# A change to a kernel

A Trainium2 kernel in Tile for eight cores. Each change is traced through the code before it is run; then its result is given, and at the end why.

## The inputs

From the reference program:

~~~python
D_MODEL = 1024
BATCH = 1
SEQ = 1024
DEPTH = 2
CTX_LEN = 256
GRID_W = 64
N_MIXERS = 2
EPS = 1e-6
N_MOD = 6
POOL_WINDOWS = (2, 4, 8, 16)
POOL_GROUPS = 4
POOL_GROUP_DIM = D_MODEL // POOL_GROUPS
MLSTM_HEADS = 8
MLSTM_V_DIM = D_MODEL // MLSTM_HEADS
MLSTM_QK_DIM = MLSTM_V_DIM // 2
MLSTM_QK_WIDTH = MLSTM_HEADS * MLSTM_QK_DIM
MLSTM_V_WIDTH = MLSTM_HEADS * MLSTM_V_DIM
MLSTM_IN_WIDTH = 2 * MLSTM_QK_WIDTH + 2 * MLSTM_V_WIDTH + 4 * MLSTM_HEADS
MLSTM_CHUNK = 64
D_FF = ((8 * D_MODEL // 3 + 255) // 256) * 256
CONV_K = 3
N_POOL_LAYERS = (DEPTH + 1) // 2
N_MLSTM_LAYERS = DEPTH // 2
kernel_name = 'hybrid_pool_mlstm_dit_block'
_drawn_inputs = setup_float32
def setup_float32(seed: int = 0) -> dict:
    key = jax.random.key(0)
    ks = jax.random.split(key, 20)
    nrm = jax.random.normal
    f32 = jnp.float32
    b_gate = jnp.concatenate([0.1 * nrm(ks[10], (N_MLSTM_LAYERS, 2 * MLSTM_HEADS), f32),
                              3.0 + 0.5 * nrm(ks[11], (N_MLSTM_LAYERS, 2 * MLSTM_HEADS), f32)], axis=-1)
    return {
        'x': nrm(ks[0], (BATCH, SEQ, D_MODEL), f32),
        'c': nrm(ks[1], (BATCH, D_MODEL), f32),
        'ctx': nrm(ks[2], (BATCH, CTX_LEN, D_MODEL), f32),
        'c_ctx': nrm(ks[3], (D_MODEL,), f32),
        'mod_w': nrm(ks[4], (DEPTH, D_MODEL, N_MOD * D_MODEL), f32) * D_MODEL ** -0.5,
        'mod_b': 0.02 * nrm(ks[5], (DEPTH, N_MOD * D_MODEL), f32),
        'norm_g': 1.0 + 0.05 * nrm(ks[6], (DEPTH, 4, D_MODEL), f32),
        'pool_w': nrm(ks[7], (N_POOL_LAYERS, POOL_GROUPS, POOL_GROUP_DIM, POOL_GROUP_DIM), f32) * POOL_GROUP_DIM ** -0.5,
        'pool_scale': 1.0 + 0.05 * nrm(ks[8], (N_POOL_LAYERS, D_MODEL), f32),
        'mlstm_w_in': nrm(ks[9], (N_MLSTM_LAYERS, D_MODEL, MLSTM_IN_WIDTH), f32) * D_MODEL ** -0.5,
        'mlstm_b_gate': b_gate,
        'mlstm_conv_w': nrm(ks[12], (N_MLSTM_LAYERS, CONV_K, CONV_K, 1, 2 * MLSTM_QK_WIDTH), f32) / CONV_K,
        'mlstm_conv_b': 0.02 * nrm(ks[13], (N_MLSTM_LAYERS, 2 * MLSTM_QK_WIDTH), f32),
        'mlstm_w_out': nrm(ks[14], (N_MLSTM_LAYERS, MLSTM_V_WIDTH, D_MODEL), f32) * MLSTM_V_WIDTH ** -0.5,
        'ffn_w_in': nrm(ks[15], (DEPTH, D_MODEL, 2 * D_FF), f32) * D_MODEL ** -0.5,
        'ffn_conv_w': nrm(ks[16], (DEPTH, CONV_K, CONV_K, 1, D_FF), f32) / CONV_K,
        'ffn_conv_b': 0.02 * nrm(ks[17], (DEPTH, D_FF), f32),
        'ffn_w_out': nrm(ks[18], (DEPTH, D_FF, D_MODEL), f32) * D_FF ** -0.5,
    }
def setup_float32(seed=0):
    import zlib
    import numpy as np
    out = dict(_drawn_inputs(seed))
    spreads = {}
    factors = {'ctx': 2.817, 'mlstm_conv_b': 5.006, 'ffn_conv_b': 5.22}
    for name, (base, spread) in spreads.items():
        noise = np.random.default_rng([zlib.crc32(name.encode()), seed]).standard_normal(out[name].shape)
        drawn = base * np.exp(spread * noise) if base else spread * noise
        out[name] = jnp.asarray(drawn.astype(out[name].dtype))
    for name, factor in factors.items():
        out[name] = (out[name] * factor).astype(out[name].dtype)
    return out
def setup_inputs():
    return {k: jnp.asarray(v).astype(jnp.bfloat16) for k, v in setup_float32(0).items()}
~~~

## The kernel

This version passes the check below. Parts that the changes do not touch are left out, as marked.

~~~python
import contextlib
import numpy as np
from concourse import mybir
import concourse.bass as bass
from concourse.replica_groups import get_cc_xor_peer_info
bf16 = mybir.dt.bfloat16
f32 = mybir.dt.float32
AF = mybir.ActivationFunctionType
ALU = mybir.AluOpType
GROUPS = [list(range(8))]
EPS = 1e-6
FW = (128, 128, 96)
FOFF = (0, 128, 256)
def input_shard_spec():
    s8 = ("core_a", "core_b", "hbm")
    return {
        "x": (None, s8, None),
        "mod_w": (None, None, s8),
        "mod_b": (None, s8),
        "ffn_conv_w": (None, None, None, None, s8),
        "ffn_conv_b": (None, s8),
    }
def _pool_matrix(n, win):
    pos = np.arange(n)
    lo = np.clip(pos - win // 2, 0, n)
    hi = np.clip(pos - win // 2 + win, 0, n)
    m = np.zeros((n, n), np.float32)
    for t in range(n):
        m[lo[t]:hi[t], t] = np.float32(1.0) / np.float32(hi[t] - lo[t])
        m[t, t] -= 1.0
    return m
# ... lines 32 to 70 left out
    trib = np.where(s[:, None] >= s[None, :], -1.0, 0.0)
    cf = np.concatenate([eye, edir, q, trif, trib], 1).astype(np.float32)
    return cb.astype(ml_dtypes.bfloat16), mc.astype(ml_dtypes.bfloat16), cf
def kernel(tc, ins, outs):
    nc = tc.nc
    with contextlib.ExitStack() as st:
        _body(tc, nc, ins, outs, st)
def _body(tc, nc, ins, outs, st):
# ... lines 79 to 82 left out
    ET = mybir.EngineType
    order = [None]
    def manual(*more):
        if order[0] is not None:
            order[0].__exit__(None, None, None)
        order[0] = tc.manual_schedule(engines={ET.PE, ET.Activation, ET.SP, *more})
        order[0].__enter__()
    st.callback(lambda: order[0].__exit__(None, None, None))
    manual()
    def T(shape, dt, name, tag=None):
        return pool.tile(shape, dt, name=name, tag=tag or name)
    def W(shape, dt, name):
        return (work1 if name in ("th", "zz", "sq", "yg", "rsl") else work).tile(shape, dt, name=name, tag=name)
    def PS(name="ps"):
        return psum.tile([128, 512], f32, name=name, tag="bank")
    def after(dma, inst):
        tc.add_manual_dep(
            dma.ins, inst.ins.name,
            mybir.DependencyInfo(mybir.DependencyClass.Sync, mybir.DependencyReason.DATA),
            reason="prefetch order")
    def coll(out, in_, stream=None, **kw):
        with tc.collective(replica_groups=GROUPS, shared_outs=[out], sems=1, stream=stream) as cc:
            (sem,) = cc.sems
            n = cc.remote_dma_broadcast_einops(out, in_, remote_sem=sem, **kw)
            cc.wait_inc(sem, n, acquire=[out])
    def coll_pieces(outs_, ins_, stream, **kw):
        with tc.collective(replica_groups=GROUPS, shared_outs=outs_, sems=len(outs_), stream=stream) as cc:
            n = [cc.remote_dma_broadcast_einops(o, i, remote_sem=sem, **kw)
                 for o, i, sem in zip(outs_, ins_, cc.sems)]
            for o, k, sem in zip(outs_, n, cc.sems):
                cc.wait_inc(sem, k, acquire=[o])
    mm = nc.tensor.matmul
    def warm(n):
        p = PS()
        for i in range(n):
            mm(p[:], lhsT=cb[:, 0:128], rhs=cb[:, 128:640], start=True, stop=True)
    act = nc.scalar.activation
    V = nc.vector
# ... lines 121 to 124 left out
    def table(name):
        nc.scalar.preload_act_table_set(name)
    EXPLN, SILU, EXPTANH = "natural_log_exp_and_others", "silu_and_others", "exp_and_others"
    RSQRT = "abs_reciprocal_sqrt_and_small"
# ... lines 129 to 133 left out
    modw = [T([128, 8, 768], bf16, "modw0", "modw"), None]
# ... lines 135 to 163 left out
    identb = cb[:, 0:128]
# ... lines 165 to 168 left out
    identf = cf[:, 0:128]
# ... lines 170 to 174 left out
    wvog = T([128, 8, 260], bf16, "wvog")
# ... lines 176 to 183 left out
    for g in range(4):
        nc.sync.dma_start(out=bgate[:, g:g + 1],
                          in_=ins["mlstm_b_gate"][0:1, bass.ds(pid + 8 * g, 1)].to_broadcast([128, 1]))
    def load_mlstm(gate):
        ds = [nc.sync.dma_start(out=cb[:, 640:2048], in_=cb_d[:, 640:2048]),
              nc.sync.dma_start(out=cf[:], in_=cf_d[:, :]),
              nc.sync.dma_start(out=wqk[:, :, 0:64], in_=mwi[:, :, bass.ds(pid * 64, 64)]),
              nc.sync.dma_start(out=wqk[:, :, 64:128], in_=mwi[:, :, bass.ds(pid * 64 + 512, 64)]),
              nc.sync.dma_start(out=wvog[:, :, 0:128], in_=mwi[:, :, bass.ds(pid * 128 + 1024, 128)]),
              nc.sync.dma_start(out=wvog[:, :, 132:260], in_=mwi[:, :, bass.ds(pid * 128 + 2048, 128)])]
        for g in range(4):
            nc.sync.dma_start(out=wvog[:, :, 128 + g:129 + g], in_=mwi[:, :, bass.ds(pid + (3072 + 8 * g), 1)])
        for d in ds:
            after(d, gate)
# ... lines 198 to 201 left out
    one1 = T([1, 128], f32, "one1")
# ... lines 203 to 226 left out
    def mod_vectors(l):
        p = PS()
        for i in range(6):
            for k in range(8):
                mm(p[:, 2 * i:2 * i + 2], lhsT=modw[l][:, k, 128 * i:128 * i + 128], rhs=sT[:, k, :],
                   start=(k == 0), stop=(k == 7))
        mv = W([128, 6, 2], f32, "mv")
        V.tensor_tensor(mv[:], p[:, 0:12].rearrange("p (i v) -> p i v", v=2),
                        mbc[:, 6 * l:6 * l + 6].unsqueeze(2).to_broadcast([128, 6, 2]), op=ALU.add)
        coll(mods[l][:].rearrange("p j k v -> p (j k v)").rearrange("p (r f) -> p r f", r=8),
             mv[:].rearrange("p i v -> p (i v)"), stream="mod", repeat="R p f -> S p R f")
# ... lines 238 to 242 left out
    def G(l, j):
        return ng[:, (l * 4 + j) * 8:(l * 4 + j) * 8 + 8]
# ... lines 245 to 247 left out
    def mlstm_consts():
        for tap in range(9):
            nc.gpsimd.tensor_scalar(mdiag[:, tap, :], identb, mcol[:, tap:tap + 1], None, op0=ALU.mult)
        nc.gpsimd.tensor_copy(bg[:], bgate[:])
    fdc = T([128, 3, 3, 128], bf16, "fdc0", "fdc")
    def build_ctx_diag():
        for ft in range(3):
            for dx in range(3):
                nc.gpsimd.tensor_scalar(fdc[0:FW[ft], ft, dx, 0:FW[ft]], identb[0:FW[ft], 0:FW[ft]],
                                        fcw[0:FW[ft], ft, 3 + dx:4 + dx], None, op0=ALU.mult)
    NT = 160
    XT = T([128, 8, NT], f32, "XT")
    def rms_tok(src, n, name):
        junk = W([128, 8, 160], bf16, "sq")[:].rearrange("p k t -> p (k t)")[:, 0:1024]
        ss = T([128, 1], f32, name + "ss")
        act(junk[0:n], src[:], AF.Square, accum_out=ss[0:n])
        act(ss[0:n], ss[0:n], AF.Abs_reciprocal_sqrt, scale=1.0 / 1024, bias=epst[0:n])
        return ss
# ... lines 266 to 271 left out
    DTG = ((0, 1, 2), (3, 4, 5), (6, 7))
    def yview(p, n, nt):
        return p[:, 0:n * nt].rearrange("p (k t) -> p k t", t=nt)
# ... lines 275 to 290 left out
    def gvec(name, l, j, gj, one_plus):
        t = T([128, 8, 2], f32, name)
        gb = G(l, gj).unsqueeze(2).to_broadcast([128, 8, 2])
        if one_plus:
            gs1_inst.append(V.scalar_tensor_tensor(t[:], mods[l][:, j], 1.0, gb, op0=ALU.add, op1=ALU.mult))
        else:
            V.tensor_tensor(t[:], mods[l][:, j], gb, op=ALU.mult)
        return t
# ... lines 299 to 302 left out
    w0 = (nc.sync.dma_start(out=wg[0][:], in_=fwin[0][:, :, bass.ds(pid * 352 + 2816, 352)]),
          nc.sync.dma_start(out=wu[0][:], in_=fwin[0][:, :, bass.ds(pid * 352, 352)]))
# ... lines 305 to 328 left out
    def shift(l, j):
        t = T([128, 8, 2], bf16, "shb%d%d" % (l, j))
        V.tensor_copy(t[:], mods[l][:, j])
        return t
    def ffn_bias(l, sh=None):
        sh = sh or shift(l, 3)
        p = PS()
        for h, w in enumerate((wg[l], wu[l])):
            for ft in range(3):
                for k in range(8):
                    mm(p[0:FW[ft], 2 * (3 * h + ft):2 * (3 * h + ft) + 2], lhsT=w[:, k, FOFF[ft]:FOFF[ft] + FW[ft]],
                       rhs=sh[:, k, :], start=(k == 0), stop=(k == 7))
        t = T([128, 2, 3, 2], f32, "fb%d" % l)
        pv = p[:, 0:12].rearrange("p (h f v) -> p h f v", h=2, f=3)
        def store(copy=V.tensor_copy):
            copy(t[:, :, 0:2], pv[:, :, 0:2])
            copy(t[0:96, :, 2], pv[0:96, :, 2])
        return t, store
# ... lines 347 to 358 left out
    def rstd_from(pss, nt, name):
        r = W([128, nt], bf16, name)
        act(r[:], pss[:, 0:nt], AF.Abs_reciprocal_sqrt, scale=1.0 / 1024, bias=epst[:])
        return r
    PIECES = ((0,), (1,), (2, 3), (4, 5), (6, 7))
    class Chain:
        def __init__(self, br, nt, name, s3w=None, late=False):
            self.late = late
            self.br, self.nt, self.name, self.s3w = br, nt, name, s3w
            self.yb = W([128, 8, nt], bf16, "yg")
            self.sq = W([128, 8, nt], bf16, "sq")
            self.h = T([128, 8, nt], bf16, "h" + name, "us1")
            self.p3, self.p1, self.p2 = PS(), PS(), PS()
        def evac(self, gi, yv):
            dts = DTG[gi]
            n, s = len(dts), slice(dts[0], dts[-1] + 1)
            act(self.sq[:, s, :], yv[:, 0:n, :], AF.Square)
            if gi == 1 and self.late:
                self.yv1 = yv
                return
            if gi == 2 and self.late:
                self.copy(1, self.yv1)
            self.copy(gi, yv)
        def copy(self, gi, yv):
            dts, xgg = DTG[gi], self.br[3]
            n, s = len(dts), slice(dts[0], dts[-1] + 1)
            (V.tensor_copy if gi == 1 and not self.late else nc.scalar.copy)(self.yb[:, s, :], yv[:, 0:n, :])
            V.tensor_tensor(xgg[:, s, :], self.yb[:, s, :], xgg[:, s, :], op=ALU.mult)
            if gi == 0 or (gi == 1 and not self.late):
                self.scale(gi)
        def scale(self, gi):
            dts, ggs = DTG[gi], self.br[1]
            n, s = len(dts), slice(dts[0], dts[-1] + 1)
            for t0, t1, v in ((0, 128, 0), (128, self.nt, 1)):
                if t1 > t0:
                    V.tensor_tensor(self.h[:, s, t0:t1], self.yb[:, s, t0:t1],
                                    ggs[:, s, v:v + 1].to_broadcast([128, n, t1 - t0]), op=ALU.mult)
        def sums(self, gi):
            nt = self.nt
            for dt in DTG[gi]:
                w = onesb[:] if self.s3w is None else self.s3w[:, dt:dt + 1].to_broadcast([128, 128])
                mm(self.p3[:, 0:nt], lhsT=w, rhs=self.sq[:, dt, :], start=(dt == 0), stop=(dt == 7))
        def products(self, gi):
            gg, ggs, ggq, xgg, xgs = self.br
            nt = self.nt
            for dt in DTG[gi]:
                for t0, t1, v in ((0, 128, 0), (128, nt, 1)):
                    if t1 > t0:
                        mm(self.p2[:, t0:t1], lhsT=ggq[:, dt, v:v + 1].to_broadcast([128, 128]),
                           rhs=self.sq[:, dt, t0:t1], start=(dt == 0 and v == 0), stop=(dt == 7 and t1 == nt))
        def cross(self, gi):
            for dt in DTG[gi]:
                mm(self.p1[:, 0:self.nt], lhsT=onesb[:], rhs=self.br[3][:, dt, :], start=(dt == 0), stop=(dt == 7))
        def finish(self, fill):
# ... lines 413 to 427 left out
            def wide(r):
                return r[:].unsqueeze(1).to_broadcast([128, 2, nt])
# ... lines 430 to 440 left out
            hq = [pool.tile([128, 8, len(ks), nt], bf16, name="%s_%d" % (self.name, q), tag="hq%d" % q)
# ... lines 442 to 445 left out
            return [t[:, :, i, :] for t, ks in zip(hq, PIECES) for i in range(len(ks))]
        def update(self, q, add=True):
            gg, nt, yb, s = self.br[0], self.nt, self.yb, slice(2 * q, 2 * q + 2)
            for t0, t1, v in ((0, 128, 0), (128, nt, 1)):
                if t1 > t0:
                    V.tensor_tensor(yb[:, s, t0:t1], yb[:, s, t0:t1], gg[:, s, v:v + 1].to_broadcast([128, 2, t1 - t0]),
                                    op=ALU.mult)
            V.tensor_tensor(yb[:, s, :], yb[:, s, :], self.r1[:].unsqueeze(1).to_broadcast([128, 2, nt]), op=ALU.mult)
            if add:
                V.tensor_tensor(XT[:, s, 0:nt], XT[:, s, 0:nt], yb[:, s, :], op=ALU.add)
    def ffn_mid(l, hq, nt, fb, hooks):
        ctx = nt > 128
        aR = [pool.tile([128, 8, nt], bf16, name="aR%d_%d" % (l, ft), tag="aR%d" % ft) for ft in range(3)]
        aT = [pool.tile([128, 8, nt], bf16, name="aT%d_%d" % (l, ft), tag="aT%d" % ft) for ft in range(3)]
        us = [T([128, 8, nt], bf16, "us%d_%d" % (l, ft), ("cw", "us1", "h")[ft]) for ft in range(3)]
        slc = [None] * 3
        bufs = []
# ... lines 463 to 467 left out
        ACT_TAPS, DVE_TAPS = (1, 4, 7), (0, 2, 3, 5, 6, 8)
# ... lines 469 to 484 left out
        def store_g(ft, pp):
            fw = FW[ft]
            for hh in range(2):
                act(gpx[ft][0:fw, 1 + 8 * hh:9 + 8 * hh, 1:65],
                    pp[hh][0:fw, :].rearrange("p (r t) -> p r t", t=64), AF.Identity, bias=fb[0:fw, 0, ft, 0:1])
            if ctx:
                act(gpc[ft][0:fw, 1:257], pp[2][0:fw, 0:256], AF.Identity, bias=fb[0:fw, 0, ft, 1:2])
        def store_u(ft, pp):
            fw = FW[ft]
            for hh in range(2):
                act(us[ft][0:fw, 4 * hh:4 * hh + 4, 0:128], pp[hh][0:fw, :].rearrange("p (r t) -> p r t", t=128),
                    AF.Identity, bias=fb[0:fw, 1, ft, 0:1])
        def ctx_product(ft, pp):
            fw = FW[ft]
            if ctx:
                V.scalar_tensor_tensor(aT[ft][0:fw, :, 128:160], pp[2][0:fw, 0:256].rearrange("p (r t) -> p r t", t=32),
                                       fb[0:fw, 1, ft, 1:2], slc[ft][0:fw, :].rearrange("p (r t) -> p r t", t=32),
                                       op0=ALU.add, op1=ALU.mult)
        def conv_ctx(ft):
            if not ctx:
                return
            fw = FW[ft]
            pc = PS()
            for dx in range(3):
                mm(pc[0:fw, 0:256], lhsT=fdc[0:fw, ft, dx, 0:fw], rhs=gpc[ft][0:fw, dx:dx + 256],
                   start=(dx == 0), stop=(dx == 2))
            slc[ft] = T([128, 256], bf16, "slc%d" % ft)
            act(slc[ft][0:fw, :], pc[0:fw, 0:256], AF.Silu, bias=fcw[0:fw, ft, 18 + l:19 + l])
        def tap_args(ft, tap):
            fw, dy, dx = FW[ft], tap // 3, tap % 3
            return gpx[ft][0:fw, dy:dy + 16, dx:dx + 64], fcw[0:fw, ft, 9 * l + tap:9 * l + tap + 1]
        def act_taps(ft, which):
            for i in which:
                src, w = tap_args(ft, ACT_TAPS[i])
                act(pa[(3 * ft + i) % 4][0:FW[ft]], src, AF.Identity, scale=w)
        def conv_steps(ft):
            fw = FW[ft]
            a = acc[ft][0:fw]
            def prod(i):
                src, w = tap_args(ft, DVE_TAPS[i])
                V.tensor_scalar(a if i == 0 else pd[i % 3][0:fw], src, w, None, op0=ALU.mult)
            def add(p, sl=slice(0, 16)):
                V.tensor_tensor(a[:, sl], a[:, sl], p[0:fw, sl], op=ALU.add)
            prod(0)
# ... lines 529 to 540 left out
        def run(steps, n=99):
            for _ in range(n):
                next(steps, None)
        def silu(ft):
            fw = FW[ft]
            res = []
            for hh in range(2):
                sl = W([128, 512], bf16, "sl")[0:fw, :]
                act(sl.rearrange("p (r t) -> p r t", t=64), acc[ft][0:fw, 8 * hh:8 * hh + 8, :], AF.Silu,
                    bias=fcw[0:fw, ft, 18 + l:19 + l])
                res.append(sl)
            return res
        def finish(ft, sls):
            fw = FW[ft]
            for hh in range(2):
                rk = slice(4 * hh, 4 * hh + 4)
                V.tensor_tensor(aT[ft][0:fw, rk, 0:128], sls[hh].rearrange("p (r t) -> p r t", t=128),
                                us[ft][0:fw, rk, 0:128], op=ALU.mult)
            coll(aR[ft][0:fw], aT[ft][0:fw], stream="main", rearrange="R p S f -> S p R f")
# ... lines 560 to 567 left out
        c0, c1, c2 = conv_steps(0), conv_steps(1), conv_steps(2)
# ... lines 569 to 601 left out
    def load_wout(l, gate):
        w = pool.tile([128, 8, 3, 1024], bf16, name="wout%d" % l, tag="wout")
        src = ins["ffn_w_out"][l].rearrange("(r f) o -> f r o", f=352)
        for ft in range(3):
            for q in range(4):
                d = nc.sync.dma_start(out=w[0:FW[ft], 2 * q:2 * q + 2, ft, :],
                                      in_=src[FOFF[ft]:FOFF[ft] + FW[ft], 2 * q:2 * q + 2, :])
                if gate is not None:
                    after(d, gate)
        wout[l] = w
# ... lines 612 to 626 left out
        sl = slice(dts[0], dts[-1] + 1)
# ... lines 628 to 643 left out
    def fill0():
        pS = PS()
        for dt in range(8):
            mm(pS[:, 0:NT], lhsT=onesb[:], rhs=sqx[:, dt, :], start=(dt == 0), stop=(dt == 7))
        for ft in range(3):
            mm(pk[0:FW[ft], 32 * ft:32 * ft + 20], lhsT=fcr[:, FOFF[ft]:FOFF[ft] + FW[ft]], rhs=identb[0:20, 0:20],
               start=True, stop=True)
        mm(pk[:, 96:105], lhsT=mcr[:], rhs=identb[0:9, 0:9], start=True, stop=True)
        mm(pk[:, 112:113], lhsT=mcb[:], rhs=half1[:, 0:1], start=True, stop=True)
        fbs.append(ffn_bias(0, sh03))
        return pS
    hq = ch.finish(fill0)
# ... lines 656 to 667 left out
    modw[1] = T([128, 8, 768], bf16, "modw1", "modw")
    def pre0(inst):
        for i in range(2):
            d = nc.sync.dma_start(out=modw[1][:, 4 * i:4 * i + 4, :], in_=mw_d[1][:, 4 * i:4 * i + 4, :])
            after(d, inst)
        load_wout(0, inst)
        load_mlstm(inst)
# ... lines 675 to 684 left out
    def shift_products():
        for vec in range(2):
            for k in range(8):
                mm(pvb[vec][:, 0:260], lhsT=sh[:, k, vec:vec + 1].to_broadcast([128, 128]), rhs=wvog[:, k, :],
                   start=(k == 0), stop=(k == 7))
        for k in range(8):
            mm(pqb[:, 0:2], lhsT=wqk[:, k, :], rhs=sh[:, k, :], start=(k == 0), stop=(k == 7))
    hq = ch.finish(shift_products)
    vb = T([128, 2, 260], f32, "vb")
# ... lines 694 to 701 left out
    wg[1] = T([128, 8, 352], bf16, "wg1", "wg")
    def load_late(gate):
        ds = [nc.sync.dma_start(out=wg[1][:], in_=fwin[1][:, :, bass.ds(pid * 352 + 2816, 352)]),
              nc.sync.dma_start(out=wu[1][:], in_=fwin[1][:, :, bass.ds(pid * 352, 352)])]
        ds += [nc.sync.dma_start(out=mwo[:, 4 * i:4 * i + 4, :],
                                 in_=ins["mlstm_w_out"][0].rearrange("(k p) o -> p k o", p=128)[:, 4 * i:4 * i + 4, :])
               for i in range(2)]
        for d in ds:
            after(d, gate)
        load_wout(1, gate)
    GL = T([128, 256], f32, "GL")
    nc.gpsimd.memset(GL[:], 0.0)
    GLb = T([128, 2, 256], bf16, "GLb")
    trib = T([128, 2, 2, 128], bf16, "trib", "xt")
    for d in range(2):
        for w in range(2):
            nc.gpsimd.tensor_copy(trib[:, d, w, :], tri[d])
    qs = T([128, 2, 1024], bf16, "qs")
    v1 = T([128, 10, 129], bf16, "v1", "cw")
    cmx = T([42, 128], f32, "cmx")
    nc.gpsimd.memset(cmx[:], 0.0)
    ends = T([42, 2], f32, "ends")
    nc.gpsimd.memset(ends[:], 0.0)
    nrl = T([42, 1], f32, "nrl")
    nc.gpsimd.memset(nrl[:], 0.0)
    at = T([128, 128], bf16, "at")
    nc.gpsimd.memset(at[:], 0.0)
    nrb = T([128, 2, 128], bf16, "nrb")
    nc.gpsimd.memset(nrb[:], 0.0)
    mrow = T([1, 64], f32, "mrow")
    nc.gpsimd.memset(mrow[:], 0.0)
    so = T([128, 8, 128], f32, "so", "aR0")
    hctx = T([128, 8, 8, 32], bf16, "hctx", "aR1")
    warm(7)
    manual(ET.DVE)
    V.memset(qs[64:128, 0, :], 0.0)
    V.memset(qs[0:64, 1, :], 0.0)
    V.memset(v1[:, :, 128:129], 1.0)
    pqk = [PS(), PS(), PS()]
    VT = ((2, 3, 4), (5, 6, 7), (8, 9), (0, 1))
    pvt = [PS() for _ in VT]
    for ks in PIECES:
        for k in ks:
            for hh in range(2):
                mm(pqk[hh][:].rearrange("p (r t) -> p r t", t=128), lhsT=wqk[:, k, :],
                   rhs=hq[k][:, 4 * hh:4 * hh + 4, 0:128], start=(k == 0), stop=(k == 7))
            mm(pqk[2][:, 0:256].rearrange("p (r t) -> p r t", t=32), lhsT=wqk[:, k, :],
               rhs=hq[k][:, :, 128:160], start=(k == 0), stop=(k == 7))
            nc.scalar.copy(hctx[:, k], hq[k][:, :, 128:160])
        if ks[-1] % 2:
            ch.update(ks[-1] // 2)
        for p, tiles in zip(pvt, VT):
            for j, i in enumerate(tiles):
                for k in ks:
                    lh = hctx[:, k, 4 * i:4 * i + 4, :].rearrange("p r t -> p (r t)") if i < 2 else hq[k][:, i - 2, 0:128]
                    ginst = mm(p[:, 132 * j:132 * j + 132], lhsT=lh, rhs=wvog[:, k, 0:132],
                               start=(k == 0 and j == 0), stop=(k == 7 and j == len(tiles) - 1))
    load_late(ginst)
    V.tensor_tensor(vb[:, :, 128:132], vb[:, :, 128:132], bg[:].unsqueeze(1).to_broadcast([128, 2, 4]), op=ALU.add)
    gg2 = gvec("gg2_1", 1, 5, 3, False)
    ggs = T([128, 2, 8], bf16, "ggs")
    V.tensor_copy(ggs[:, 0, :], gg2[:, :, 0])
    V.tensor_tensor(ggs[:, 1, :], gg2[:, :, 0], ggs[:, 0, :], op=ALU.subtract)
    NX = 128
    br = branch("_m", gg1, gs2, NX, ("fdc", "aT1"), (range(8),))
    mgx, mgc = gpx[0], gpc[0]
    act(mgc[:, 1:257], pqk[2][:, 0:256], AF.Identity, bias=qb[:, 1:2])
    for hh in range(2):
        act(mgx[:, 1 + 8 * hh:9 + 8 * hh, 1:65], pqk[hh][:].rearrange("p (r t) -> p r t", t=64), AF.Identity,
            bias=qb[:, 0:1])
    def vview(b):
        n = len(VT[b])
        return n, pvt[b][:, 0:132 * n].rearrange("p (j f) -> p j f", f=132), vb[:, 1 if b == 3 else 0]
    gcol = T([128, 10, 4], f32, "gcol")
    for b, tiles in enumerate(VT):
        n, pv, bias = vview(b)
        V.tensor_tensor(gcol[:, tiles[0]:tiles[-1] + 1, :], pv[:, :, 128:132],
                        bias[:, 128:132].unsqueeze(1).to_broadcast([128, n, 4]), op=ALU.add)
    gp = gcol[:].rearrange("p i (w d) -> p w d i", w=2)
    lfr = T([128, 2, 10], f32, "lfr")
# ... lines 782 to 785 left out
    V.scalar_tensor_tensor(lsa[:], lfr[:], -1.0, lfr[:], op0=ALU.mult, op1=ALU.max)
    act(lsa[:], lsa[:], AF.Exp, scale=-1.0)
    act(lsa[:], lsa[:], AF.Ln, bias=1.0)
    table(EXPTANH)
    V.tensor_copy(GL[:, 0:10], gp[:, 0, 0, :])
    V.tensor_copy(GL[:, 32:34], gp[:, 0, 1, 1::-1])
    V.tensor_copy(GL[:, 34:42], gp[:, 0, 1, 9:1:-1])
    V.scalar_tensor_tensor(GL[:, 64:256].rearrange("p (d x) -> p d x", x=96)[:, :, 0:10], lfr[:], 0.0, lsa[:],
                           op0=ALU.min, op1=ALU.subtract)
    V.tensor_copy(GLb[:, 0, :], GL[:])
    V.tensor_tensor(GLb[:, 1, :], GL[:], GLb[:, 0, :], op=ALU.subtract)
    for b, tiles in enumerate(VT):
        n, pv, bias = vview(b)
        V.tensor_tensor(v1[:, tiles[0]:tiles[-1] + 1, 0:128], pv[:, :, 0:128],
                        bias[:, 0:128].unsqueeze(1).to_broadcast([128, n, 128]), op=ALU.add)
    def token_proj(tiles, col, dest, bias):
        p = PS()
        n = len(tiles)
        pv = p[:, 0:128 * n].rearrange("p (c f) -> p c f", c=n)
        for c, i in enumerate(tiles):
            for k in range(8):
                if i < 2:
                    lh = hctx[:, k, 4 * i:4 * i + 4, :].rearrange("p r t -> p (r t)")
                else:
                    lh = hq[k][:, i - 2, 0:128]
                mm(pv[:, c, :], lhsT=lh, rhs=wvog[:, k, col:col + 128], start=(k == 0), stop=(k == 7))
        return lambda: V.tensor_tensor(dest, pv, bias.to_broadcast([128, n, 128]), op=ALU.add)
    def o_proj(tiles):
        return token_proj(tiles, 132, so[:, tiles[0] - 2:tiles[-1] - 1, :], vb[:, 0:1, 132:260])
    qk = T([128, 1280], bf16, "qk", "aT2")
    def conv_qk(out, n, taps, src, mid=None):
        p = PS()
        for j, tap in enumerate(taps):
            if mid is not None and j == 4:
                mid()
            o, s = src(p, tap)
            mm(o, lhsT=mdiag[:, tap, :], rhs=s, start=(j == 0), stop=False)
        mm(p[:, 0:n], lhsT=mcb[:], rhs=half1[:, 0:n], start=False, stop=True)
        th = W([128, 512], f32, "th")
        act(th[:, 0:n], p[:, 0:n], AF.Tanh)
        return lambda: V.scalar_tensor_tensor(out, th[:, 0:n], 1.0, p[:, 0:n], op0=ALU.add, op1=ALU.mult)
    def conv_x(hh, mid=None):
        return conv_qk(qk[:, 256 + 512 * hh:768 + 512 * hh], 512, range(9), lambda p, tap: (
            p[:].rearrange("p (r t) -> p r t", t=64),
            mgx[:, 8 * hh + tap // 3:8 * hh + tap // 3 + 8, tap % 3:tap % 3 + 64]), mid)
    thc = conv_qk(qk[:, 0:256], 256, (3, 4, 5), lambda p, tap: (p[:, 0:256], mgc[:, tap - 3:tap + 253]))
    pA = PS()
    for d in range(2):
        for part in range(2):
            mm(pA[0:42, 0:256], lhsT=GLb[:, part, 64 + 64 * d:106 + 64 * d], rhs=trib[:, d].rearrange("p w t -> p (w t)"),
               start=(d == 0 and part == 0), stop=False)
    for part in range(2):
        mm(pA[0:42, 0:128], lhsT=GLb[:, part, 0:42], rhs=identb, start=False, stop=(part == 1))
    F, B = slice(0, 10), slice(32, 42)
    u = T([42, 128], f32, "u")
    V.tensor_copy(u[:], pA[0:42, 0:128])
    V.tensor_tensor_scan(out=cmx[F, :], data0=u[F, :], data1=u[F, :], initial=-3e38, op0=ALU.max, op1=ALU.max)
    V.tensor_tensor_scan(out=cmx[B, ::-1], data0=u[B, ::-1], data1=u[B, ::-1], initial=-3e38, op0=ALU.max, op1=ALU.max)
    for sl, col in ((F, 127), (B, 0)):
        V.tensor_copy(ends[sl, 0:1], pA[sl, 128 + col:129 + col])
        V.tensor_copy(ends[sl, 1:2], cmx[sl, col:col + 1])
    thc()
    thl = conv_x(0)
    pB = PS()
    for w in range(2):
        mm(pB[0:1, 64 * w:64 * w + 42], lhsT=ends[:, w:w + 1], rhs=identf[0:42, 0:42], start=True, stop=True)
    crow = T([1, 42], f32, "crow")
    V.tensor_copy(crow[:], pB[0:1, 64:106])
    for d in range(2):
        V.tensor_tensor_scan(out=mrow[:, 32 * d + 1:32 * d + 11], data0=crow[:, 32 * d:32 * d + 10],
                             data1=pB[0:1, 32 * d:32 * d + 10], initial=0.0, op0=ALU.max, op1=ALU.subtract)
    thl()
    pC = PS()
    thh = conv_x(1, lambda: mm(pC[0:42, 0:1], lhsT=mrow[:, 0:42], rhs=one1[:, 0:1], start=True, stop=True))
    mp = T([42, 1], f32, "mp")
    V.tensor_copy(mp[:], pC[0:42, 0:1])
    nr = T([42, 128], f32, "nr")
    V.tensor_scalar(nr[:], cmx[:], mp[:], -1.0, op0=ALU.max, op1=ALU.mult)
    V.tensor_copy(nrl[F], nr[F, 127:128])
    V.tensor_copy(nrl[B], nr[B, 0:1])
    emt = T([42, 128], f32, "emt")
    V.tensor_tensor(emt[:], nr[:], pA[0:42, 128:256], op=ALU.add)
    wend = T([42, 128], f32, "wend")
    act(wend[:], u[:], AF.Exp, bias=nrl[:])
    act(emt[:], emt[:], AF.Exp)
    acol = T([42, 1], f32, "acol")
    act(acol[:], nrl[:], AF.Exp, bias=mp[:])
    act(at[0:42, :], nr[:], AF.Exp, bias=mp[:])
    aq = T([42, 10], f32, "aq")
    thh()
    V.tensor_scalar(aq[:], Qsel[0:42, :], acol[:], None, op0=ALU.mult)
    kq = T([128, 1024], bf16, "kq")
    kw = T([128, 2, 10, 64], bf16, "kw")
    def kq_half(hh):
        p = PS()
        mm(p[:], lhsT=swap, rhs=qk[:, 256 + 512 * hh:768 + 512 * hh], start=True, stop=True)
        nc.scalar.copy(kq[:, 512 * hh:512 * hh + 512], p[:])
    def k_turn(lo, hi):
        p = PS()
        for i in range(lo, hi):
            mm(p[:, 64 * (i - lo):64 * (i - lo) + 64], lhsT=qk[64:128, 128 * i:128 * i + 128], rhs=swap[64:128, 0:64],
               start=True, stop=True)
        def weigh(a, b):
            for d in range(2):
                top = 64 + (43 if a > 1 else 33) - a
                wv = tcol[:, 64 + a:64 + b] if d == 0 else tcol[:, top:top - (b - a):-1]
                V.tensor_tensor(kw[:, d, a:b, :], p[:, 64 * (a - lo):64 * (b - lo)].rearrange("p (i k) -> p i k", k=64),
                                wv.unsqueeze(2).to_broadcast([128, b - a, 64]), op=ALU.mult)
        return weigh
    wlo = k_turn(0, 6)
    kq_half(0)
    pD = PS()
    for w, t in enumerate((u, wend, emt)):
        mm(pD[:, 64 * w:64 * w + 42], lhsT=t[:], rhs=identf[0:42, 0:42], start=True, stop=True)
    mm(pD[:, 192:202], lhsT=edir[0:42, :], rhs=aq[:], start=True, stop=True)
    whi = k_turn(6, 10)
    kq_half(1)
    tcol = T([128, 202], f32, "tcol")
    V.tensor_copy(tcol[:, 64:106], pD[:, 64:106])
    wlo(0, 2)
    wlo(2, 6)
    whi(6, 10)
    V.tensor_copy(tcol[:, 192:202], pD[:, 192:202])
    V.tensor_copy(tcol[:, 0:42], pD[:, 0:42])
    V.tensor_copy(tcol[:, 128:170], pD[:, 128:170])
    ast = tcol[:, 192:202]
    V.tensor_copy(nrb[0:42, 0, :], nr[:])
    V.tensor_tensor(nrb[0:42, 1, :], nr[:], nrb[0:42, 0, :], op=ALU.subtract)
    def row(d, c):
        return 2 + c if d == 0 else 41 - c
    dw = T([128, 2, 8, 128], bf16, "dw", "aR2")
    sw = T([128, 2, 8, 128], bf16, "sw", "aT0")
    def dweights(hh, d):
        p = PS()
        mm(p[:].rearrange("p (c t) -> p c t", c=4), lhsT=identb, rhs=masks[d].unsqueeze(1).to_broadcast([128, 4, 128]),
           start=True, stop=False)
        for c4 in range(4):
            rw = row(d, 4 * hh + c4)
            for part in range(2):
                mm(p[:, 128 * c4:128 * c4 + 128], lhsT=identb[:, rw:rw + 1].to_broadcast([128, 128]), rhs=nrb[:, part, :],
                   start=False, stop=(c4 == 3 and part == 1))
        for c4 in range(4):
            c = 4 * hh + c4
            act(dw[:, d, c, :], p[:, 128 * c4:128 * c4 + 128], AF.Exp, bias=tcol[:, row(d, c):row(d, c) + 1])
    def scores(hh):
        p = PS()
        for c4 in range(4):
            c = 4 * hh + c4
            mm(p[:, 128 * c4:128 * c4 + 128], lhsT=kq[0:64, 128 * c:128 * c + 128],
               rhs=qk[0:64, 256 + 128 * c:384 + 128 * c], start=True, stop=True)
        def weigh():
            for d in range(2):
                V.tensor_tensor(sw[:, d, 4 * hh:4 * hh + 4, :], dw[:, d, 4 * hh:4 * hh + 4, :],
                                p[:].rearrange("p (c t) -> p c t", t=128), op=ALU.mult)
        return weigh
    seqb = [1, 0, 9, 8, 7, 6, 5, 4, 3, 2]
    def qscaled(hh):
        p = PS()
        for c in range(4):
            mm(p[:, 128 * c:128 * c + 128], lhsT=E2[:, 128 * (4 * hh + c):128 * (4 * hh + c) + 128], rhs=at[:],
               start=True, stop=True)
        sl = slice(512 * hh, 512 * hh + 512)
        nc.scalar.copy(atb[:, sl], p[:])
        nc.gpsimd.tensor_tensor(qs[0:64, 0, sl], atb[0:64, sl], qk[0:64, 256 + 512 * hh:768 + 512 * hh], op=ALU.mult)
        nc.gpsimd.tensor_tensor(qs[64:128, 1, sl], atb[64:128, sl], kq[64:128, sl], op=ALU.mult)
    Cb = T([128, 8, 129], bf16, "Cb")
    atb = T([128, 1024], bf16, "atb", "us1")
    qscaled(0)
    pst = [PS() for _ in range(3)]
    for j in range(9):
        o = pst[j // 3][:, 129 * (j % 3):129 * (j % 3) + 129]
        mm(o[0:64], lhsT=kw[:, 0, j, :], rhs=v1[:, j, :], start=True, stop=True)
        lastg = mm(o[64:128], lhsT=kw[:, 1, seqb[j], :], rhs=v1[:, seqb[j], :], start=True, stop=True)
    qscaled(1)
    w0 = scores(0)
    dweights(0, 0)
    dweights(0, 1)
    Call = T([128, 8, 129], f32, "Call", "poolw")
    V.tensor_copy(Call[:, 0, :], pst[0][:, 0:129])
    for j in range(1, 9):
        V.scalar_tensor_tensor(Call[:, j % 8, :], Call[:, j - 1, :], ast[:, j:j + 1],
                               pst[j // 3][:, 129 * (j % 3):129 * (j % 3) + 129], op0=ALU.mult, op1=ALU.add)
    nc.scalar.copy(Cb[:, 0:3, :], Call[:, 1:4, :])
    nc.scalar.copy(Cb[:, 3:7, :], Call[:, 4:8, :])
    nc.scalar.copy(Cb[:, 7, :], Call[:, 0, :])
    hsT = T([128, 8, 128], bf16, "hsT", "h")
    hsA = T([128, 8, 128], bf16, "hsA", "kw")
    def outputs(cs):
        res = []
        for c in cs:
            p = PS()
            for d in range(2):
                o = p[:, 129 * d:129 * d + 129]
                mm(o, lhsT=sw[:, d, c, :], rhs=v1[:, 2 + c, :], start=True, stop=False)
                jj = c if d == 0 else 7 - c
                mm(o, lhsT=qs[:, d, 128 * c:128 * c + 128], rhs=Cb[:, jj, :], start=False, stop=True)
            res.append(p)
        return res
    def normalise(cs, ps):
        den = W([128, 4, 2], f32, "den")
        for i in range(4):
            act(den[:, i, :], ps[i][:, 128:258:129], AF.Abs)
        t0 = W([128, 4, 128], f32, "t0")
        for i in range(4):
            nc.scalar.copy(t0[:, i, :], ps[i][:, 0:128])
        return den, t0
    def gate(cs):
        s = slice(cs[0], cs[0] + 4)
        act(so[:, s, :], so[:, s, :], AF.Tanh, scale=0.5)
        nc.gpsimd.tensor_scalar(so[:, s, :], so[:, s, :], 0.5, 0.5, op0=ALU.mult, op1=ALU.add)
    def combine(cs, ps, den, t0):
        for i, c in enumerate(cs):
            V.tensor_tensor(den[:, i, :], den[:, i, :], tcol[:, 130 + c:170 - c:39 - 2 * c], op=ALU.max)
        rec = W([128, 4, 2], f32, "rec")
        V.reciprocal(rec[:], den[:])
        V.tensor_tensor(rec[:, :, 1], rec[:, :, 1], den[:, :, 0], op=ALU.mult)
        hs = hsA[:, cs[0]:cs[0] + 4, :]
        for i in range(4):
            V.scalar_tensor_tensor(t0[:, i, :], ps[i][:, 129:257], rec[:, i, 1:2], t0[:, i, :],
                                   op0=ALU.mult, op1=ALU.add)
        for i, c in enumerate(cs):
            V.scalar_tensor_tensor(hs[:, i, :], t0[:, i, :], rec[:, i, 0:1], so[:, c, :], op0=ALU.mult, op1=ALU.mult)
        return hs
    def turn(cs, hs):
        for h in range(2):
            p2 = PS()
            for i in range(2):
                mm(p2[:, 128 * i:128 * i + 128], lhsT=hs[:, 2 * h + i, :], rhs=identb, start=True, stop=True)
            c0 = cs[2 * h]
            nc.scalar.copy(hsT[:, c0:c0 + 2, :], p2[:, 0:256].rearrange("p (c t) -> p c t", t=128))
    lo, hi = (0, 1, 2, 3), (4, 5, 6, 7)
    olo = o_proj((2, 3, 4, 5))
    w0()
    olo()
    plo = outputs(lo)
    nlo = normalise(lo, plo)
    gate(lo)
    dweights(1, 0)
    dweights(1, 1)
    w1 = scores(1)
    hlo = combine(lo, plo, *nlo)
    ohi = o_proj((6, 7, 8, 9))
    w1()
    ohi()
    pxt = [PS(), PS()]
    def xt_turn(a, b):
        for dt in range(a, b):
            mm(pxt[dt // 4][:, 128 * (dt % 4):128 * (dt % 4) + 128], lhsT=XT[:, dt, 0:128], rhs=identf,
               start=(dt % 4 == 0), stop=False)
    xt_turn(0, 2)
    phi = outputs(hi)
    nhi = normalise(hi, phi)
    gate(hi)
    turn(lo, hlo)
    fb, fb_store = ffn_bias(1)
    xt_turn(2, 6)
    hhi = combine(hi, phi, *nhi)
    fb_store()
    turn(hi, hhi)
    pg = [PS(), PS()]
    for hh in range(2):
        for i in range(4):
            for part in range(2):
                mm(pg[hh][:, 128 * i:128 * i + 128], lhsT=ggs[:, part, 4 * hh + i:4 * hh + i + 1].to_broadcast([128, 128]),
                   rhs=identb, start=(part == 0), stop=(part == 1))
    ggb = T([128, 1024], f32, "ggb", "kq")
    for hh in range(2):
# ... lines 1053 to 1058 left out
    ch = Chain(br, NX, "hq2")
    for gi, dts in enumerate(DTG):
        p = PS()
        v = yview(p, 3, NX)
        for i, dt in enumerate(dts):
            for R in range(8):
                mm(v[:, i, :], lhsT=mwo[:, R, dt * 128:dt * 128 + 128], rhs=hsR[:, R, :], start=(R == 0), stop=(R == 7))
        ch.evac(gi, v)
    hq = ch.finish(lambda: warm(4))
    table(SILU)
    for q in range(4):
        ch.update(q, add=False)
    xtok = T([128, 1024], f32, "xtok", "kw")
    def turn_y(inst):
        for dt in range(8):
            mm(pxt[dt // 4][:, 128 * (dt % 4):128 * (dt % 4) + 128], lhsT=ch.yb[:, dt, :], rhs=identb,
               start=False, stop=(dt % 4 == 3))
    def store_x():
        for hh in range(2):
            nc.scalar.copy(xtok[:, 512 * hh:512 * hh + 512], pxt[hh][:])
# ... lines 1079 to 1083 left out
    COLS = ((0, 512), (512, 256), (768, 256))
# ... lines 1085 to 1087 left out
        for p, (c0, n) in zip(pd, COLS):
# ... lines 1089 to 1094 left out
    for i, (p, (c0, n)) in enumerate(zip(pd, COLS)):
# ... lines 1096 to 1104 left out
        sl = slice(256 * q, 256 * q + 256)
# ... lines 1106 to 1122 left out
    for hh in range(2):
# ... lines 1124 to 1127 left out
~~~

## The check

Each version is built for the chip and then run in the instruction-level simulator with its race detector on. The run must end, and the outputs must be finite and agree with the reference within bounds. A version can fail by a data race, a semaphore race, a deadlock, NaN or inf, wrong values, a read of memory that it has not written, or a refusal by the build. The simulator fills memory that was never written with NaN and refuses most reads of bytes that still belong to an earlier tile. Tile gives a tile its slot at its first write; tiles of one tag take their slots in the order in which the code first writes them, while other ready work may be reordered; a deadlock over slots is found when the kernel is built. The race detector takes semaphore waits and drains, with what follows from them, as order. Queue order serves between TensorE's matmuls and transposes, except in the row-tile case below; on another engine it does not order a compute instruction's write after an earlier compute instruction's read, whatever the distance. It also counts as data races, when nothing orders them, two engines on one PSUM bank and 32-partition quadrant, reads included; two matmuls from different row tiles of one tiling mode into one bank and quadrant; and two Pool instructions in which different Q7 cores both read or both write the same 16 partitions, the cores being counted from each operand's start partition. A wait on an engine's compute instruction covers its earlier compute instructions. Most reads of SBUF or PSUM bytes last written under another tensor's name are refused, padding included.

## Change 1, to the kernel above

~~~diff
--- before.py
+++ after.py
@@ -726,7 +726,7 @@
     nc.gpsimd.memset(nrl[:], 0.0)
     at = T([128, 128], bf16, "at")
     nc.gpsimd.memset(at[:], 0.0)
-    nrb = T([128, 2, 128], bf16, "nrb")
+    nrb = T([128, 4, 128], bf16, "nrb")
     nc.gpsimd.memset(nrb[:], 0.0)
     mrow = T([1, 64], f32, "mrow")
     nc.gpsimd.memset(mrow[:], 0.0)
@@ -794,48 +794,56 @@
                            op0=ALU.min, op1=ALU.subtract)
     V.tensor_copy(GLb[:, 0, :], GL[:])
     V.tensor_tensor(GLb[:, 1, :], GL[:], GLb[:, 0, :], op=ALU.subtract)
-    for b, tiles in enumerate(VT):
+    def store_v(b):
         n, pv, bias = vview(b)
+        tiles = VT[b]
         V.tensor_tensor(v1[:, tiles[0]:tiles[-1] + 1, 0:128], pv[:, :, 0:128],
                         bias[:, 0:128].unsqueeze(1).to_broadcast([128, n, 128]), op=ALU.add)
-    def token_proj(tiles, col, dest, bias):
+    vbo = T([128, 128], bf16, "vbo")
+    V.tensor_copy(vbo[:], vb[:, 0, 132:260])
+    def o_proj(c0):
         p = PS()
-        n = len(tiles)
-        pv = p[:, 0:128 * n].rearrange("p (c f) -> p c f", c=n)
-        for c, i in enumerate(tiles):
-            for k in range(8):
-                if i < 2:
-                    lh = hctx[:, k, 4 * i:4 * i + 4, :].rearrange("p r t -> p (r t)")
-                else:
-                    lh = hq[k][:, i - 2, 0:128]
-                mm(pv[:, c, :], lhsT=lh, rhs=wvog[:, k, col:col + 128], start=(k == 0), stop=(k == 7))
-        return lambda: V.tensor_tensor(dest, pv, bias.to_broadcast([128, n, 128]), op=ALU.add)
-    def o_proj(tiles):
-        return token_proj(tiles, 132, so[:, tiles[0] - 2:tiles[-1] - 1, :], vb[:, 0:1, 132:260])
+        pv = p[:].rearrange("p (c f) -> p c f", c=4)
+        def part(cs, last):
+            for c in cs:
+                for k in range(8):
+                    mm(pv[:, c, :], lhsT=hq[k][:, c0 + c, 0:128], rhs=wvog[:, k, 132:260],
+                       start=(c == 0 and k == 0), stop=False)
+            if last:
+                mm(pv, lhsT=identb, rhs=vbo[:].unsqueeze(1).to_broadcast([128, 4, 128]), start=False, stop=True)
+        def gate():
+            sl = slice(c0, c0 + 4)
+            act(so[:, sl, :], pv, AF.Tanh, scale=0.5)
+            nc.gpsimd.tensor_scalar(so[:, sl, :], so[:, sl, :], 0.5, 0.5, op0=ALU.mult, op1=ALU.add)
+        return part, gate
     qk = T([128, 1280], bf16, "qk", "aT2")
-    def conv_qk(out, n, taps, src, mid=None):
+    def conv_qk(out, n, taps, src, buf, mid=None, at=4):
         p = PS()
         for j, tap in enumerate(taps):
-            if mid is not None and j == 4:
+            if mid is not None and j == at:
                 mid()
             o, s = src(p, tap)
             mm(o, lhsT=mdiag[:, tap, :], rhs=s, start=(j == 0), stop=False)
         mm(p[:, 0:n], lhsT=mcb[:], rhs=half1[:, 0:n], start=False, stop=True)
-        th = W([128, 512], f32, "th")
+        th = W([128, n], f32, buf)
         act(th[:, 0:n], p[:, 0:n], AF.Tanh)
         return lambda: V.scalar_tensor_tensor(out, th[:, 0:n], 1.0, p[:, 0:n], op0=ALU.add, op1=ALU.mult)
-    def conv_x(hh, mid=None):
+    def conv_x(hh, mid, at):
         return conv_qk(qk[:, 256 + 512 * hh:768 + 512 * hh], 512, range(9), lambda p, tap: (
             p[:].rearrange("p (r t) -> p r t", t=64),
-            mgx[:, 8 * hh + tap // 3:8 * hh + tap // 3 + 8, tap % 3:tap % 3 + 64]), mid)
-    thc = conv_qk(qk[:, 0:256], 256, (3, 4, 5), lambda p, tap: (p[:, 0:256], mgc[:, tap - 3:tap + 253]))
-    pA = PS()
-    for d in range(2):
+            mgx[:, 8 * hh + tap // 3:8 * hh + tap // 3 + 8, tap % 3:tap % 3 + 64]), ("yg", "th")[hh], mid, at)
+    thc = conv_qk(qk[:, 0:256], 256, (3, 4, 5), lambda p, tap: (p[:, 0:256], mgc[:, tap - 3:tap + 253]), "sq")
+    pA, pB, pC = PS(), PS(), PS()
+    def decay_sums():
+        for d in range(2):
+            for part in range(2):
+                mm(pA[0:42, 0:256], lhsT=GLb[:, part, 64 + 64 * d:106 + 64 * d],
+                   rhs=trib[:, d].rearrange("p w t -> p (w t)"), start=(d == 0 and part == 0), stop=False)
         for part in range(2):
-            mm(pA[0:42, 0:256], lhsT=GLb[:, part, 64 + 64 * d:106 + 64 * d], rhs=trib[:, d].rearrange("p w t -> p (w t)"),
-               start=(d == 0 and part == 0), stop=False)
-    for part in range(2):
-        mm(pA[0:42, 0:128], lhsT=GLb[:, part, 0:42], rhs=identb, start=False, stop=(part == 1))
+            mm(pA[0:42, 0:128], lhsT=GLb[:, part, 0:42], rhs=identb, start=False, stop=(part == 1))
+    thl = conv_x(0, decay_sums, 6)
+    store_v(0)
+    store_v(1)
     F, B = slice(0, 10), slice(32, 42)
     u = T([42, 128], f32, "u")
     V.tensor_copy(u[:], pA[0:42, 0:128])
@@ -844,19 +852,20 @@
     for sl, col in ((F, 127), (B, 0)):
         V.tensor_copy(ends[sl, 0:1], pA[sl, 128 + col:129 + col])
         V.tensor_copy(ends[sl, 1:2], cmx[sl, col:col + 1])
+    def turn_ends():
+        for w in range(2):
+            mm(pB[0:1, 64 * w:64 * w + 42], lhsT=ends[:, w:w + 1], rhs=identf[0:42, 0:42], start=True, stop=True)
+    thh = conv_x(1, turn_ends, 6)
+    thl()
     thc()
-    thl = conv_x(0)
-    pB = PS()
-    for w in range(2):
-        mm(pB[0:1, 64 * w:64 * w + 42], lhsT=ends[:, w:w + 1], rhs=identf[0:42, 0:42], start=True, stop=True)
     crow = T([1, 42], f32, "crow")
     V.tensor_copy(crow[:], pB[0:1, 64:106])
     for d in range(2):
         V.tensor_tensor_scan(out=mrow[:, 32 * d + 1:32 * d + 11], data0=crow[:, 32 * d:32 * d + 10],
                              data1=pB[0:1, 32 * d:32 * d + 10], initial=0.0, op0=ALU.max, op1=ALU.subtract)
-    thl()
-    pC = PS()
-    thh = conv_x(1, lambda: mm(pC[0:42, 0:1], lhsT=mrow[:, 0:42], rhs=one1[:, 0:1], start=True, stop=True))
+    mm(pC[0:42, 0:1], lhsT=mrow[:, 0:42], rhs=one1[:, 0:1], start=True, stop=True)
+    store_v(2)
+    store_v(3)
     mp = T([42, 1], f32, "mp")
     V.tensor_copy(mp[:], pC[0:42, 0:1])
     nr = T([42, 128], f32, "nr")
@@ -874,6 +883,9 @@
     aq = T([42, 10], f32, "aq")
     thh()
     V.tensor_scalar(aq[:], Qsel[0:42, :], acol[:], None, op0=ALU.mult)
+    for i, t in enumerate((nr, u)):
+        V.tensor_copy(nrb[0:42, 2 * i, :], t[:])
+        V.tensor_tensor(nrb[0:42, 2 * i + 1, :], t[:], nrb[0:42, 2 * i, :], op=ALU.subtract)
     kq = T([128, 1024], bf16, "kq")
     kw = T([128, 2, 10, 64], bf16, "kw")
     def kq_half(hh):
@@ -892,8 +904,10 @@
                 V.tensor_tensor(kw[:, d, a:b, :], p[:, 64 * (a - lo):64 * (b - lo)].rearrange("p (i k) -> p i k", k=64),
                                 wv.unsqueeze(2).to_broadcast([128, b - a, 64]), op=ALU.mult)
         return weigh
+    olo, glo = o_proj(0)
     wlo = k_turn(0, 6)
     kq_half(0)
+    olo((0, 1), False)
     pD = PS()
     for w, t in enumerate((u, wend, emt)):
         mm(pD[:, 64 * w:64 * w + 42], lhsT=t[:], rhs=identf[0:42, 0:42], start=True, stop=True)
@@ -906,11 +920,8 @@
     wlo(2, 6)
     whi(6, 10)
     V.tensor_copy(tcol[:, 192:202], pD[:, 192:202])
-    V.tensor_copy(tcol[:, 0:42], pD[:, 0:42])
     V.tensor_copy(tcol[:, 128:170], pD[:, 128:170])
     ast = tcol[:, 192:202]
-    V.tensor_copy(nrb[0:42, 0, :], nr[:])
-    V.tensor_tensor(nrb[0:42, 1, :], nr[:], nrb[0:42, 0, :], op=ALU.subtract)
     def row(d, c):
         return 2 + c if d == 0 else 41 - c
     dw = T([128, 2, 8, 128], bf16, "dw", "aR2")
@@ -923,10 +934,12 @@
             rw = row(d, 4 * hh + c4)
             for part in range(2):
                 mm(p[:, 128 * c4:128 * c4 + 128], lhsT=identb[:, rw:rw + 1].to_broadcast([128, 128]), rhs=nrb[:, part, :],
-                   start=False, stop=(c4 == 3 and part == 1))
-        for c4 in range(4):
-            c = 4 * hh + c4
-            act(dw[:, d, c, :], p[:, 128 * c4:128 * c4 + 128], AF.Exp, bias=tcol[:, row(d, c):row(d, c) + 1])
+                   start=False, stop=False)
+        sel = identb[:, row(d, 4 * hh):row(d, 4 * hh) + 4] if d == 0 else identb[:, row(d, 4 * hh):row(d, 4 * hh) - 4:-1]
+        for part in range(2):
+            mm(p[:].rearrange("p (c t) -> p c t", c=4), lhsT=nrb[:, 2 + part, :],
+               rhs=sel.unsqueeze(2).to_broadcast([128, 4, 128]), start=False, stop=(part == 1))
+        act(dw[:, d, 4 * hh:4 * hh + 4, :], p[:].rearrange("p (c t) -> p c t", c=4), AF.Exp)
     def scores(hh):
         p = PS()
         for c4 in range(4):
@@ -950,21 +963,28 @@
         nc.gpsimd.tensor_tensor(qs[64:128, 1, sl], atb[64:128, sl], kq[64:128, sl], op=ALU.mult)
     Cb = T([128, 8, 129], bf16, "Cb")
     atb = T([128, 1024], bf16, "atb", "us1")
+    dweights(0, 0)
+    dweights(0, 1)
     qscaled(0)
+    olo((2, 3), True)
+    glo()
     pst = [PS() for _ in range(3)]
     for j in range(9):
         o = pst[j // 3][:, 129 * (j % 3):129 * (j % 3) + 129]
         mm(o[0:64], lhsT=kw[:, 0, j, :], rhs=v1[:, j, :], start=True, stop=True)
-        lastg = mm(o[64:128], lhsT=kw[:, 1, seqb[j], :], rhs=v1[:, seqb[j], :], start=True, stop=True)
+        mm(o[64:128], lhsT=kw[:, 1, seqb[j], :], rhs=v1[:, seqb[j], :], start=True, stop=True)
+    w0 = scores(0)
     qscaled(1)
-    w0 = scores(0)
-    dweights(0, 0)
-    dweights(0, 1)
     Call = T([128, 8, 129], f32, "Call", "poolw")
     V.tensor_copy(Call[:, 0, :], pst[0][:, 0:129])
     for j in range(1, 9):
         V.scalar_tensor_tensor(Call[:, j % 8, :], Call[:, j - 1, :], ast[:, j:j + 1],
                                pst[j // 3][:, 129 * (j % 3):129 * (j % 3) + 129], op0=ALU.mult, op1=ALU.add)
+    dweights(1, 0)
+    dweights(1, 1)
+    w1 = scores(1)
+    ohi, ghi = o_proj(4)
+    ohi(range(4), True)
     nc.scalar.copy(Cb[:, 0:3, :], Call[:, 1:4, :])
     nc.scalar.copy(Cb[:, 3:7, :], Call[:, 4:8, :])
     nc.scalar.copy(Cb[:, 7, :], Call[:, 0, :])
@@ -989,10 +1009,6 @@
         for i in range(4):
             nc.scalar.copy(t0[:, i, :], ps[i][:, 0:128])
         return den, t0
-    def gate(cs):
-        s = slice(cs[0], cs[0] + 4)
-        act(so[:, s, :], so[:, s, :], AF.Tanh, scale=0.5)
-        nc.gpsimd.tensor_scalar(so[:, s, :], so[:, s, :], 0.5, 0.5, op0=ALU.mult, op1=ALU.add)
     def combine(cs, ps, den, t0):
         for i, c in enumerate(cs):
             V.tensor_tensor(den[:, i, :], den[:, i, :], tcol[:, 130 + c:170 - c:39 - 2 * c], op=ALU.max)
@@ -1014,28 +1030,20 @@
             c0 = cs[2 * h]
             nc.scalar.copy(hsT[:, c0:c0 + 2, :], p2[:, 0:256].rearrange("p (c t) -> p c t", t=128))
     lo, hi = (0, 1, 2, 3), (4, 5, 6, 7)
-    olo = o_proj((2, 3, 4, 5))
     w0()
-    olo()
+    w1()
     plo = outputs(lo)
     nlo = normalise(lo, plo)
-    gate(lo)
-    dweights(1, 0)
-    dweights(1, 1)
-    w1 = scores(1)
     hlo = combine(lo, plo, *nlo)
-    ohi = o_proj((6, 7, 8, 9))
-    w1()
-    ohi()
+    phi = outputs(hi)
+    nhi = normalise(hi, phi)
+    ghi()
     pxt = [PS(), PS()]
     def xt_turn(a, b):
         for dt in range(a, b):
             mm(pxt[dt // 4][:, 128 * (dt % 4):128 * (dt % 4) + 128], lhsT=XT[:, dt, 0:128], rhs=identf,
                start=(dt % 4 == 0), stop=False)
     xt_turn(0, 2)
-    phi = outputs(hi)
-    nhi = normalise(hi, phi)
-    gate(hi)
     turn(lo, hlo)
     fb, fb_store = ffn_bias(1)
     xt_turn(2, 6)
~~~

### Trace

1. Hunks in order.
 - `nrb` grows from [128, 2, 128] to [128, 4, 128] bf16.
 - The v1 loop becomes `store_v(b)`. `vbo` is new. `token_proj` goes, and `o_proj(c0)` now returns `part` and `gate`.
 - `conv_qk` takes `buf` and `at`; its scratch moves to work1 tags "sq", "yg" and "th".
 - `pA, pB, pC` are made together. `decay_sums` and `turn_ends` run inside the convolutions, and the pC matmul stands alone.
 - `nrb` receives nr and u. The copy to `tcol[:, 0:42]` goes. `dweights` adds u by matmul and takes one Exp.
 - `olo`, `glo`, `dweights`, `scores`, `ohi` and `ghi` move. `lastg` and the old `gate(cs)` go.

2. PSUM slots through the convolutions. PE, Activation and DVE are each in code order here. Seven banks are live after the projections (pqk 3, pvt 4). The three pqk banks are freed by the Identity acts into `mgc` and `mgx`, which precede the convolutions. First writes then run: thc's p, thl's p, pA (at j == 6), thh's p, pB (at j == 6), pC. With pvt still held, thh's p is the eighth live bank and pB would be the ninth. Can pvt[0] be freed before pB? `store_v(0)` stands on DVE before the copy to `u`, and needs only finished pvt matmuls and vb. It waits on nothing in conv_x(1), so the bank comes free. pC can use pvt[1] or a convolution bank.

3. Is there a cycle at `turn_ends`? PE in conv_x(1) stops at j = 6 for `ends`. DVE reaches `ends` after store_v(0), store_v(1), u and the scans, which need pA from conv_x(0). `thl()` and `thc()` come later on DVE and need tanh results whose matmuls are already issued. The pC matmul needs `mrow`, written after them; store_v(2) and store_v(3) depend on neither pC nor anything later on PE. No cycle.

4. Scratch tags with one buffer each: thc is [128, 256] f32 in "sq" (1024 bytes), thl [128, 512] f32 in "yg" (2048), thh in "th". The earlier "yg" and "sq" tiles of the Chain were 8·160·2 = 2560 bytes, so there is no growth. The old yb is last read by `ch.update(ks[-1] // 2)` with q = 3, earlier on DVE; the old sq is read by chain sums before `hq` exists. The next Chain is built after all three are consumed. Three tanh results can therefore wait together, which the new order thl(), thc(), thh() needs. The parameter `at` shadows the tile only inside `conv_qk` and `conv_x`; `qscaled` still sees the tile.

5. v1: VT gives blocks 2:5, 5:8, 8:10 and 0:2. All four `store_v` calls stand before the pst matmuls, and column 128 keeps its memset. All ten rows are written.

6. `o_proj(0)`: start is true only at c = 0, k = 0. Do c = 1, 2 and 3 begin cleanly? By the Trainium skill's PSUM page, a first_mm clears the written-bits of the whole 2 KiB bank over the written quadrants, here all four, and a later flagless matmul overwrites where the bit is clear. Each column group then accumulates k = 1..7. The matmuls between `olo((0, 1), False)` and `olo((2, 3), True)` target other tiles' banks, so the bits stay.
 The last matmul adds identity times vbo over [128, 4, 128]: out[t, c, f] += vbo[t, f]. vb came from matmuls with a broadcast lhsT, so its rows are alike, and vbo is a bf16 copy of `vb[:, 0, 132:260]`. Rounding of about 2^-9 in a sigmoid argument is small. The index `hq[k][:, c0 + c, 0:128]` equals the old i - 2.

7. `gate` reads pv on Activation after the closing matmul and writes so; Pool then scales so in SBUF only, so Pool touches no PSUM. `glo` covers so[0:4] and `ghi` so[4:8], each before its `combine`. The Pool products of `qscaled` touch qs, atb, qk and kq, not so.

8. `dweights` values. Formerly the exponent was mask + nr[row, t], with bias u[row, s] from tcol. Now lhsT = nrb[:, 2 + part, :] and rhs selects rows, giving out[s, c, t] = u[row(c), s]. For d = 0, hh = 0, sel is columns 2..5; hh = 1 gives 6..9. For d = 1, hh = 0, the slice 41:37:-1 gives 41..38; hh = 1 gives 37:33:-1, so 37..34. These match `row(d, c)` = 41 - c. The high and low bf16 parts leave roughly 2^-17 relative error in u.
 Are the contracted rows finite? Rows 42..127 of nrb hold the Pool memset of the whole enlarged tile. Rows 0..41 come from nr and u, and u is a full copy of pA[0:42, 0:128]; GL is memset, so its gap columns are zero. No NaN enters. The stop moves to the last of these matmuls.

9. Removed copy to `tcol[:, 0:42]`: remaining readers are 64:106 by `weigh`, 192:202 by ast, and 130 + c with 169 - c by `combine`. Columns 0:42 have no printed reader left. `lastg` has no printed reader either; the omitted lines are not guessed at.

10. Slots from `k_turn` on. First writes: wlo, kq0, olo, pD, whi, kq1, dw00, dw01, qscaled0, three pst, scores0, qscaled1, dw10, dw11, scores1, ohi. Of the banks before pst, only olo's waits on PE work after `qscaled(0)` (olo((2, 3))). The others released before pst need only Activation copies or DVE weighs whose inputs PE has already issued: nrb is on DVE before tcol, and wlo needs pD. So dw00, dw01 and qscaled0 find banks.
 pst is freed by the Call chain, which needs kw, v1 and ast. Before `outputs(lo)` the lasting holders are scores0, scores1 and ohi: 3 + 4 = 7.

11. Could `outputs(hi)` starve? ohi stays until `ghi`, which follows normalise(hi) on Activation, and normalise(hi) needs phi[3]. With ohi 1, plo 4 and phi[0..2] 3, that is eight, so phi[3] needs a plo bank. `combine(lo)` on DVE frees them. It follows w0() and w1(), needs normalise(lo) and so[0:4] from `glo`, all earlier, and waits on no part of phi. Slots come from a free pool, not strict rotation, since pxt outlives many later banks. After that, ohi 1, phi 4 and pxt 2 make seven; `turn(lo)` gets the eighth, and `ghi` frees another ahead of the turn copies. `ffn_bias` and `turn(hi)` follow as phi drains.

12. Legality. The new rhs has steps of ±1 and 0 along the free dim, with partitions from dim 0; the Trainium skill states no bar on that for a moving operand. Outputs are 512 fp32, one bank. The V.tensor_tensor on nrb has both SBUF inputs at partition 0. New SBUF is 512 + 256 bytes per partition. K = 128 matmuls fill the o_proj and dweights banks, so row tiles do not mix.

13. Weighing: no fault is found. The riskiest new access is the first write of phi[3] while ohi is held; `hlo = combine(lo, plo, *nlo)` closes it by freeing plo. Next is the exponent sum, closed by the `sel` indices. The forecast is a pass, the residue being unseen uses of removed names.

Verdict before the run: it passes the check (chance of passing: 85 in 100).

### Result

The version passed the check.

## Why change 1 passed

A near version deadlocked:

~~~text
concourse.bass_interp.DeadlockException: Deadlock detected!
Tile th_1588 (needed by I-1589, InstActivation from kernel.py::829) is waiting for a slot of tag 'th' (without tag= or offset=, a tile's tag is its name) of pool 'wk1' (bufs=1); all of that tag's slots are held by th_1566.
Tile oq_2244 (needed by I-2245, InstMemset from kernel.py::1088) is waiting for a slot of tag 'modw' of pool 'sb' (bufs=1); all of that tag's slots are held by mwo_1328.
If the tiles on a line above must be live at the same time, raise bufs= for their tag or give some of them another tag.
[cut]
~~~

From that version to this one:

~~~diff
--- before.py
+++ after.py
@@ -818,5 +818,5 @@
         return part, gate
     qk = T([128, 1280], bf16, "qk", "aT2")
-    def conv_qk(out, n, taps, src, mid=None, at=4):
+    def conv_qk(out, n, taps, src, buf, mid=None, at=4):
         p = PS()
         for j, tap in enumerate(taps):
@@ -826,5 +826,5 @@
             mm(o, lhsT=mdiag[:, tap, :], rhs=s, start=(j == 0), stop=False)
         mm(p[:, 0:n], lhsT=mcb[:], rhs=half1[:, 0:n], start=False, stop=True)
-        th = W([128, 512], f32, "th")
+        th = W([128, n], f32, buf)
         act(th[:, 0:n], p[:, 0:n], AF.Tanh)
         return lambda: V.scalar_tensor_tensor(out, th[:, 0:n], 1.0, p[:, 0:n], op0=ALU.add, op1=ALU.mult)
@@ -832,6 +832,6 @@
         return conv_qk(qk[:, 256 + 512 * hh:768 + 512 * hh], 512, range(9), lambda p, tap: (
             p[:].rearrange("p (r t) -> p r t", t=64),
-            mgx[:, 8 * hh + tap // 3:8 * hh + tap // 3 + 8, tap % 3:tap % 3 + 64]), mid, at)
-    thc = conv_qk(qk[:, 0:256], 256, (3, 4, 5), lambda p, tap: (p[:, 0:256], mgc[:, tap - 3:tap + 253]))
+            mgx[:, 8 * hh + tap // 3:8 * hh + tap // 3 + 8, tap % 3:tap % 3 + 64]), ("yg", "th")[hh], mid, at)
+    thc = conv_qk(qk[:, 0:256], 256, (3, 4, 5), lambda p, tap: (p[:, 0:256], mgc[:, tap - 3:tap + 253]), "sq")
     pA, pB, pC = PS(), PS(), PS()
     def decay_sums():
@@ -920,5 +920,6 @@
     wlo(2, 6)
     whi(6, 10)
-    V.tensor_copy(tcol[:, 128:202], pD[:, 128:202])
+    V.tensor_copy(tcol[:, 192:202], pD[:, 192:202])
+    V.tensor_copy(tcol[:, 128:170], pD[:, 128:170])
     ast = tcol[:, 192:202]
     def row(d, c):
~~~

The place most easily broken is the one-slot scratch tag under three tanh results. The code issues thc, then `thl = conv_x(0, decay_sums, 6)`, then `thh = conv_x(1, turn_ends, 6)`, and only then reads in the order `thl()`, `thc()`, `thh()`.

DVE and Activation are under manual order, so `thc()` cannot pass `thl()`. What keeps this right is `th = W([128, n], f32, buf)` with "sq" for thc and `("yg", "th")[hh]` for the other two: no tanh result needs another's slot.

The near version has `th = W([128, 512], f32, "th")` for all three. Its message gives 'wk1' (bufs=1) and has th_1588 waiting on th_1566. It names no closures, but tiles of one tag are first written in code order, so the first to wait is thl's, behind thc's: th_1566 is thc's and th_1588 is thl's. The thl activation then needs the slot that `thc()` frees, `thc()` stands behind `thl()`, and `thl()` needs that activation. The line on oq_2244 and mwo_1328 is likely a consequence, since later work never runs. The other difference, the split copy into `tcol`, does not touch the tag 'th': it leaves out pD[:, 170:192], which no printed matmul writes.

In the kernel before the change one tag sufficed: `thc()` preceded `thl = conv_x(0)`, and `thl()` preceded thh's convolution. The deciding rule, that a tile of a one-slot tag waits until its tag's holder is released, comes from the message.

On a chip. No chip run of this version is shown, and a pass in the simulator leaves that open.

The trace in hindsight. The forecast was right. Step 4 decided it: three tags, so "Three tanh results can therefore wait together, which the new order thl(), thc(), thh() needs"; that overstates the need, since only thc's and thl's must wait together, and the near run confirms that one.

Step 11 is false in "ohi 1, phi 4 and pxt 2 make seven; `turn(lo)` gets the eighth". A slot is taken at first write, and pxt[1] is first written at dt = 4, in `xt_turn(2, 6)`, after `turn(lo)`. The count there is 1 + 4 + 1 = 6, leaving two banks.

Step 4's single buffering and its reads of the old "sq", and step 6's equal rows of vb, rested partly on left-out lines; the message now prints bufs=1. The pass shows that the bank order of steps 10 and 11 does not deadlock in this build.

To carry over. When several producers are issued before their consumers are called, compare the order of the consumers on their in-order engine with the order of first writes on each one-slot tag: a consumer that frees a slot must not stand behind one that needs it.
